# A change to a kernel

A Trainium2 kernel in raw Bass. Each change is traced through the code before it is run; then its result is given, and at the end why.

## The inputs

From the reference program:

~~~python
D_MODEL = 1024
BATCH = 1
SEQ = 512
DEPTH = 1
N_MEM = 256
MIX_WIDTH = D_MODEL
DA_WIDTH = MIX_WIDTH // 2
CV_WIDTH = MIX_WIDTH - DA_WIDTH
DA_HEADS = 4
DA_VDIM = DA_WIDTH // DA_HEADS
DA_QKDIM = DA_VDIM // 2
ROT_DIM = DA_QKDIM // 4
ROPE_THETA = 500000.0
Q_BLOCK = 128
CV_KERNEL = 31
X_HEADS = 4
X_HEAD_DIM = D_MODEL // X_HEADS
D_FF = 2816
FFN_KERNEL = 3
EPS = 1e-6
Q_COLS = DA_HEADS * 2 * DA_QKDIM
K_COLS = DA_HEADS * 2 * DA_QKDIM
V_COLS = DA_HEADS * DA_VDIM
CV_COLS = 2 * CV_WIDTH
IN_COLS = Q_COLS + K_COLS + V_COLS + CV_COLS
SB_HEADS = 8
SB_HEAD_DIM = 128
SB_WIDTH = SB_HEADS * SB_HEAD_DIM
SB_BLOCK = 128
GDN_HEADS = 8
GDN_HEAD_DIM = 128
GDN_WIDTH = GDN_HEADS * GDN_HEAD_DIM
GDN_CONV = 4
GDN_CHUNK = 64
PEER_HEADS = 8
PEER_N_KEYS = 128
PEER_N_EXPERTS = PEER_N_KEYS * PEER_N_KEYS
PEER_D_KEY = 256
PEER_HALF = PEER_D_KEY // 2
PEER_TOPK = 16
PEER_TOKEN_BLOCK = 128
IN_WIDTH = 3 * SB_WIDTH + 3 * GDN_WIDTH + GDN_WIDTH + 2 * GDN_HEADS + 2 * D_MODEL
def setup_inputs(seed=0):
    out = dict(first_inputs(seed))
    for name, value in second_inputs(seed + 1).items():
        if name != "x":
            out[name + "_2"] = value
    return out
def setup_inputs(seed=0):
    import zlib
    import numpy as np
    out = dict(_drawn_inputs(seed))
    spreads = {}
    factors = {'subln_g': 3.09,
     'cv_ln_g': 3.518,
     'cv_ln_b': 3.933,
     'norm_cross_g': 8.0,
     'norm_mem_g': 7.666,
     'norm_ffn_g': 2.794,
     'mix_norm_w_2': 2.962,
     'sb_q_norm_w_2': 25.807,
     'sb_k_norm_w_2': 25.842,
     'gdn_out_norm_w_2': 15.914,
     'ffn_norm_w_2': 26.24}
    for name, (base, spread) in spreads.items():
        noise = np.random.default_rng([zlib.crc32(name.encode()), seed]).standard_normal(out[name].shape)
        drawn = base * np.exp(spread * noise) if base else spread * noise
        out[name] = __import__('jax').numpy.asarray(drawn.astype(out[name].dtype))
    for name, factor in factors.items():
        out[name] = (out[name] * factor).astype(out[name].dtype)
    return out
~~~

## The kernel

This version passes the check below. Parts that the changes do not touch are left out, as marked.

~~~python
import math
from contextlib import ExitStack
import numpy as np
import concourse.bass as bass
from concourse import mybir
P = 128
F32 = mybir.dt.float32
F32R = mybir.dt.float32r
U32 = mybir.dt.uint32
I32 = mybir.dt.int32
ALU = mybir.AluOpType
ACT = mybir.ActivationFunctionType
AX = mybir.AxisListType.X
D = 1024
S = 512
KB = D // P
TB = S // P
# ... lines 18 to 21 left out
FFB = 2816 // P
NH2 = 8
GROUPS = 16
EARLY = 12
BESIDE = (1, 1, 1, 2, 2, 2, 2, 5)
LATE = GROUPS - EARLY
# ... lines 28 to 31 left out
for _name, _n in (("ident", P), ("ones", P), ("swap", P), ("causal", P), ("low", P), ("ups", P), ("upi", P),
# ... lines 33 to 45 left out
TILE = {}
_at = 0
for _name, _n in (("in_u", 8), ("in_qk", 8), ("in_v", 4), ("mk", 8), ("mv", 8), ("out", 8), ("cq", 8), ("co", 8), ("up", 44),
                  ("down", 22), ("sb_qk", 16), ("sb_v", 8), ("gate_sb", 8), ("branch_sb", 8), ("ba", 1), ("gdn_qkv", 24),
                  ("z", 8), ("gate_gdn", 8), ("branch_gdn", 8), ("out2", 8), ("wq", 16), ("peer", 16 * GROUPS)):
    TILE[_name] = _at
    _at += _n
N_TILES = _at
# ... lines 54 to 59 stand in the diff
    _gate = 0 <= _t - TILE["gate_sb"] < 8
    _z = 0 <= _t - TILE["z"] < 8
    _u = 0 <= _t - TILE["in_u"] < 8
# ... lines 63 to 66 left out
def constants():
    c = np.zeros((P, N_CONST), np.float32)
    r = np.arange(P)
# ... lines 70 to 72 left out
    put("ident", np.eye(P))
    put("ones", 1.0)
    swap = np.zeros((P, P))
# ... lines 76 to 80 left out
    put("causal", np.where(r[None, :] <= r[:, None], 0.0, NEG))
    put("low", r[:, None] > r[None, :])
    put("ups", r[:, None] < r[None, :])
    put("upi", r[:, None] <= r[None, :])
    levels = np.zeros((P, 7, P))
# ... lines 86 to 89 left out
    put("levels", levels.reshape(P, -1))
    put("iota", r[None, :])
    freq = np.float32(500000.0) ** (-np.arange(0, 16, 2, dtype=np.float32) / np.float32(16))
    col = np.zeros(P)
# ... lines 94 to 100 left out
        self.eng, self.sem, self.n = eng, sem, 0
# ... lines 102 to 105 left out
class Side:
    def __init__(self, eng, sems, barrier_name, others):
        self.eng, self.sems = eng, sems
        self.n = {}
        self.phase, self.me, self.others = 0, barrier_name, others
    def wait(self, name, k=1):
        self.n[name] = self.n.get(name, 0) + k
        self.eng.wait_ge(self.sems(name), self.n[name])
    def at(self, name, value):
        if value > 0:
            self.eng.wait_ge(self.sems(name), value)
# ... lines 117 to 125 left out
    def meet(self):
        self.arrive()
        for o in self.others:
            self.eng.wait_ge(self.sems(o), self.phase)
def build(nc, a, first=True, second=True):
    with ExitStack() as ctx:
        sem_of = {}
        def sems(name):
            if name not in sem_of:
                sem_of[name] = ctx.enter_context(nc.semaphore(name))
            return sem_of[name]
# ... lines 137 to 152 left out
        def C(name, i=0, n=None):
            o, w = CONSTS[name]
            return cst[:, o + i:o + i + (n or w)]
# ... lines 156 to 167 left out
        B = {}
# ... lines 169 to 207 left out
        def emptied(E, t):
            E.eng.wait_ge(sems(f"bank_free{BANK[t]}"), BEFORE_IN_BANK[t] + 1)
        def empties(ins, t):
            ins.then_inc(sems(f"bank_free{BANK[t]}"), 1)
        def bank(t, w=S):
# ... lines 213 to 216 left out
        def square(E, x, w=S, ready="sq_ready"):
            i = E.made("sq")
            E.at("sq_used", i - 3)
            nc.scalar.activation(sq[:, i % 4, 0:w], x, ACT.Square).then_inc(sems(ready), 1)
# ... lines 221 to 238 left out
        def norm_act(E, groups, nk, src, nt=TB, split=False, squared=False, when=None, **_):
# ... lines 240 to 250 left out
        def small(n, m, at=0):
# ... lines 252 to 264 left out
        def sum_block(E, first, g=0, nt=TB):
# ... lines 266 to 274 left out
        def norm_pe(E, groups, nk, src, nt=TB, summed=False, **_):
# ... lines 276 to 281 left out
        def spread_pe(E, w=S):
# ... lines 283 to 287 left out
        def norm_dve(E, chain, groups, nk, src, gain, scale, nt=TB, split=None, dst=None, each="lo_ready"):
# ... lines 289 to 296 left out
        def root_dve(E, chain, groups, nk, scale, nt=TB, rows=False):
# ... lines 298 to 314 left out
        def diagonal(E, g, nt=TB):
# ... lines 316 to 348 left out
        def norm_beside_pe(E, b, k, at=3):
# ... lines 350 to 357 left out
        def norm_beside_dve(E, chain, b, groups, nk, src, gain, scale, dst, at=3, rows=False):
# ... lines 359 to 369 left out
        def hi_part(E, H, w=S):
# ... lines 371 to 373 left out
        def lo_part(E, what, w=S, name="lo_ready"):
# ... lines 375 to 378 left out
        X = lambda g, k: xT[:, k, :]
# ... lines 380 to 414 left out
        G = [{}, {}]
# ... lines 416 to 424 left out
        def second_pe(E, products, products_and_sums, parts_ready, one_tile, rows_tile, turn, h_hi, h_lo):
            pe = E.eng
            y_hi, y_lo = (lambda k: B["yH"][:, k, :]), (lambda k: B["yL"][:, k, :])
            def both_sums():
                E.at("var_ready", E.made("norm"))
                E.made("norm")
                E.eng.wait_ge(sems("both_used"), 2 * KB)
# ... lines 432 to 456 left out
            for n in range(8):
                rows_tile(TILE["sb_v"] + n, n % 4, y_hi, y_lo, [ps[m] for m in SBV_BANKS[n // 4]],
                          first=lambda m: value_bank_free(n // 4, m),
                          ready=lambda j: norm_beside_pe(E, n, 6 * j, 3), done="sbv_row")
# ... lines 461 to 469 left out
            def sb_sums(h, kb):
                E.at("sb_L", 3 * h + 3 - min(kb, 2))
                E.at("sb_la", 3 * h - min(kb, 2))
                mm = nc.tensor.matmul(sb_in(0, kb), C("low"), B["Lp"][:, offs[kb]:offs[kb] + qw[kb]],
# ... lines 474 to 481 left out
            one_tile(TILE["gate_sb"], h_hi, h_lo)
# ... lines 483 to 485 left out
            one_tile(TILE["gate_sb"] + 1, h_hi, h_lo)
            for h in range(NH2 + 1):
# ... lines 488 to 500 left out
                if h < 5 or h == NH2:
                    one_tile(TILE["gate_sb"] + min(h + 2, 7), h_hi, h_lo)
            products("branch_sb", 8, lambda k: B["oH"][:, k, :], lambda k: B["oL"][:, k, :],
                     ready=lambda k: E.eng.wait_ge(sems("sb_o_parts"), k + 1))
            E.arrive()
            products("ba", 1, h_hi, h_lo)
            emptied(E, TILE["ba"])
# ... lines 508 to 510 left out
            products("gdn_qkv", 8, h_hi, h_lo)
            E.wait("g_ready")
            pe.matmul(ps[6][:, 0:32], C("upi"), B["ga"][:, 1], start=True, stop=True)
# ... lines 514 to 516 left out
            tiles_beside_norm("gdn_qkv", 16)
            def turned(tb, c):
                if tb == 0:
# ... lines 520 to 525 stand in the diff
                for x in range(4):
                    mm = turn(ps[1][:, col(x)], B["gv"][:, 4 * c + x, ts])
                mm.then_inc(sems("gd_turned"), 1)
            def decays():
                for y in range(2):
                    E.wait("gd_diag")
                    pe.matmul(ps[4 + y][:, :], ones, dg[:, y, :], start=True, stop=True).then_inc(sems("gd_rows"), 1)
            def grams(tb, c):
                ts = slice(tb * P, (tb + 1) * P)
                for x in range(4):
                    pe.matmul(ps[2][:, col(x)], B["gk"][:, 4 * c + x, ts], B["gk"][:, 4 * c + x, ts], start=True, stop=True)
                for x in range(4):
                    mm = pe.matmul(ps[3][:, col(x)], B["gk"][:, 4 * c + x, ts], B["gq"][:, 4 * c + x, ts], start=True, stop=True)
                mm.then_inc(sems("gd_kk"), 1)
            E.at("rb_used", E.n["made rb"])
# ... lines 541 to 557 stand in the diff
                        turned(tb, c)
                    if c == 0:
                        one_tile(TILE["z"] + 2 * tb, h_hi, h_lo)
# ... lines 561 to 569 stand in the diff
                    for x in range(4):
                        mm = pe.matmul(ps[X_BANK[c]][:, col(x)], g["N"][:, x], g["T"][:, x] if lv else ident,
                                       start=True, stop=True)
                    mm.then_inc(sems("gd_X"), 1)
                def updates(lv, c):
                    g = G[c]
                    E.wait("gd_Xc")
                    if lv < LEVELS - 1:
                        for x in range(4):
                            mm = pe.matmul(ps[Y_BANK[c]][:, col(x)], g["R"][:, x], g["X"][:, x], start=True, stop=True)
                        mm.then_inc(sems("gd_Y"), 1)
                    for x in range(4):
                        mm = pe.matmul(ps[X_BANK[c]][:, col(x)], g["X"][:, x], g["R"][:, x], start=True, stop=True)
                    mm.then_inc(sems("gd_YT"), 1)
                off_blocks(0, 0)
                E.eng.wait_ge(sems("gd_kw"), 2 * tb + 2)
                one_tile(TILE["z"] + 2 * tb + 1, h_hi, h_lo)
# ... lines 587 to 592 stand in the diff
                        off_blocks(lv, c)
                    for c in range(2):
                        updates(lv, c)
                emptied(E, TILE["z"] + 2 * tb + 1)
                for c in range(2):
                    for x in range(4):
                        mm = pe.matmul(ps[c][:, col(x)], B["gk"][:, 4 * c + x, ts], B["state"][:, 4 * c + x], start=True, stop=True)
                    mm.then_inc(sems("gd_kS"), 1)
                for c in range(2):
                    g = G[c]
# ... lines 603 to 606 left out
                for c in range(2):
                    g = G[c]
                    E.wait("gd_vc")
                    for x in range(4):
# ... lines 611 to 616 stand in the diff
            E.arrive()
            tiles_beside_norm("gate_gdn", spread=2)
            products("branch_gdn", 8, lambda k: B["goH"][:, k, :], lambda k: B["goL"][:, k, :],
                     ready=lambda k: E.eng.wait_ge(sems("gz_done"), k + 1))
            E.arrive()
            products("out2", 8, h_hi, h_lo, ready=lambda k: E.wait("merged_parts"))
            def beside_wq(b, k):
                if b == 0:
                    E.wait("gain_ready")
                elif b == 1 and k == 6:
                    sum_added(E)
                elif b == 3 and k == 6:
                    spread_pe(E)
            for b in range(16):
                one_tile(TILE["wq"] + b, lambda k: B["gH"][:, k, :], lambda k: B["gL"][:, k, :],
                         ready=lambda k: beside_wq(b, k))
            E.meet()
            t0 = TILE["peer"]
# ... lines 635 to 642 left out
            def turn_slots(tb):
                E.at("slots_copied", 3 * tb)
# ... lines 645 to 649 left out
            for u in range(32):
                if u + 1 < 32:
                    key_scores(u + 1)
                for _ in range(BESIDE[u % 8]):
                    one_tile(t0 + n, h_hi, h_lo)
                    n += 1
# ... lines 656 to 662 stand in the diff
                E.at("gb_copied", i - 3)
                for x in range(4):
                    mm = pe.matmul(ps[2 + r][:, x * P:(x + 1) * P], B["gated"][:, r, x], B["onehot"][:, r, x],
                                   start=True, stop=True)
                mm.then_inc(sems("gb_product"), 1)
# ... lines 668 to 674 stand in the diff
                one_tile(t, lambda k: B["pzH"][:, z, k, :], lambda k: B["pzL"][:, z, k, :],
                         ready=None if group is None else lambda k: E.at("pz_ready", 8 * group + k + 1))
            t0 += 8 * EARLY
            for g in range(LATE):
                for e in range(8):
                    one_tile(t0 + e, h_hi, h_lo)
                for d in range(8):
                    v_tile(t0 + 8 + d, 0, None if d else g)
                t0 += 16
            for i in range(EARLY):
                for d in range(8):
                    v_tile(t0 + d, (i + 1) % 2, None if d else LATE + i)
                t0 += 8
            E.meet()
        def second_act(E, eng, copy_tiles, squares_behind):
# ... lines 690 to 698 left out
            emptied(E, TILE["sb_qk"] + 6)
            emptied(E, TILE["sb_qk"] + 7)
# ... lines 701 to 705 left out
            emptied(E, TILE["sb_qk"] + 14)
            emptied(E, TILE["sb_qk"] + 15)
# ... lines 708 to 718 left out
            E.meet()
# ... lines 720 to 741 left out
            for b in range(8):
                emptied(E, TILE["gate_sb"] + b)
                act.activation(B["merged"][:, b, :], B["merged"][:, b, :], ACT.Sigmoid).then_inc(sems("sb_gate"), 1)
            E.meet()
# ... lines 746 to 755 left out
            for i in range(24):
# ... lines 757 to 764 left out
                emptied(E, TILE["gdn_qkv"] + i)
                to = B[("gq", "gk", "gv")[i // 8]][:, i % 8, :]
                act.activation(to, to, ACT.Silu).then_inc(sems("g_silu"), 1)
                if i >= 8 and i % 8 == 1:
                    root_act(E, 8 * TB)
            bank4 = lambda m: ps[m][:, :].rearrange("p (x t) -> p x t", x=4)
            for tb in range(TB):
# ... lines 772 to 781 stand in the diff
                for lv in range(1, LEVELS):
                    for c in range(2):
                        E.eng.wait_ge(sems("gd_X"), 14 * tb + 2 * lv + c + 1)
                        act.activation(G[c]["X"], bank4(X_BANK[c]), ACT.Copy).then_inc(sems("gd_Xc"), 1)
                for c in range(2):
                    E.wait("gd_v")
                    act.activation(G[c]["X"], bank4(2 + c), ACT.Copy).then_inc(sems("gd_vc"), 1)
            E.meet()
            for b in range(8):
# ... lines 791 to 794 left out
                for g in spread_beside(b, 3):
                    E.eng.wait_ge(sems("gz"), g + 1)
                    act.activation(B["goH"][:, g, :], B["gq"][:, g, :], ACT.Copy).then_inc(sems("hi_ready"), 1)
# ... lines 798 to 801 left out
            E.meet()
# ... lines 803 to 810 left out
            E.meet()
            t0 = TILE["peer"]
            def early_gelu(n):
                t, slot = t0 + n, n % 4
                tile_ready(E, t)
                E.at(f"spilled{slot}", 16 * (n // 4))
                act.activation(sq[:, slot, :], bank(t), ACT.Gelu).then_inc(sems(f"bank_free{BANK[t]}"), 1)
                emptied(E, t)
                eng.dma_start(acts[n], sq[:, slot, :]).then_inc(sems(f"spilled{slot}"), 16)
            def keep_slots(tb):
                for c in range(3):
                    E.wait("slots_turned")
                    act.activation(B["slots"][:, c, tb * P:(tb + 1) * P], ps[4 + c][:, 0:P], ACT.Copy).then_inc(sems("slots_copied"), 1)
            n = 0
            for u in range(32):
                for b in range(BESIDE[u % 8]):
                    if b == 3:
                        E.wait("tk_centred")
                        act.activation(B["cv"][:], B["cv"][:], ACT.Exp, scale=st[:, 0, 40 + u // 8:41 + u // 8]).then_inc(sems("tk_exp"), 1)
                    early_gelu(n)
                    n += 1
# ... lines 832 to 838 stand in the diff
                    i = 8 * j + r
                    E.eng.wait_ge(sems("gb_product"), i + 1)
                    if r == 0:
# ... lines 842 to 848 stand in the diff
                eng.dma_start(gates[j].rearrange("p e t -> p (e t)"), stage.rearrange("p e t -> p (e t)")).then_inc(
                    sems(f"stage_out{j % 2}"), 16)
            for jj in range(2):
                E.eng.wait_ge(sems(f"stage_out{jj}"), 16 * (TG // 2))
            for b in range(4):
                E.eng.wait_ge(sems(f"spilled{b}"), 16 * 2 * EARLY)
            E.meet()
            t0 += 8 * EARLY
            by_group = gates.rearrange("g p (n e) t -> n p g (e t)", e=8)
            for g in range(LATE):
                E.at("pz_v", 8 * g)
                eng.dma_start(B["Gt"][:].rearrange("p g e t -> p g (e t)"), by_group[g + EARLY]).then_inc(sems("gates_in"), 16)
                for e in range(8):
                    n = 8 * g + e
                    tile_ready(E, t0 + e)
                    E.at("pz_v", n - 1)
                    act.activation(sq[:, e % 2, :], bank(t0 + e), ACT.Gelu).then_inc(sems(f"bank_free{BANK[t0 + e]}"), 1)
# ... lines 866 to 870 left out
                t0 += 16
            gh = gates.rearrange("g p (n f e) t -> n f p g (e t)", f=2, e=4)
            ah = acts.rearrange("(n f e) p t -> n f p e t", f=2, e=4)
            def load_half(i, f):
                E.eng.wait_ge(sems("pz_v"), 8 * (LATE + i - 1) + 4 * f + 4)
# ... lines 876 to 879 left out
            for i in range(EARLY):
                for e in range(8):
                    E.eng.wait_ge(sems("pz_v"), 8 * (LATE + i) + e + 1)
                    act.activation(B["pzH"][:, (i + 1) % 2, e, :], tmp[:, e % 4, :], ACT.Copy).then_inc(sems("pz_hi"), 1)
                    if i + 1 < EARLY and e % 4 == 3:
                        load_half(i + 1, e // 4)
            E.meet()
        def second_dve(E, eng, chain, add_tiles):
# ... lines 888 to 892 left out
            E.meet()
# ... lines 894 to 896 left out
            for h in range(NH2 + 1):
                if h < NH2:
                    E.wait("sb_t")
                    for m, o, i in parts:
# ... lines 901 to 908 left out
                        v.tensor_tensor(B["Lp"][:, d], B["Lp"][:, d], C("ups"), ALU.mult).then_inc(sems("sb_L"), 1)
                if h >= 2:
                    output_lo(h - 2)
                if h >= 1:
                    for kb in reversed(range(TB)):
# ... lines 914 to 916 left out
                        v.tensor_tensor(w_d, w_d, C("ups"), ALU.mult).then_inc(sems("sb_am"), 1)
# ... lines 918 to 933 left out
            wide = lambda ap: ap.unsqueeze(1).to_broadcast(bc)
            def decay_blocks(tb, c):
                gs = lambda m: B["ga"][:, m, tb, 4 * c:4 * c + 4].unsqueeze(2).to_broadcast(bc)
                E.at("gd_rows", 2 * (2 * tb + c))
                v.tensor_tensor(d4(0), wide(C("upi")), gs(1), ALU.mult).then_inc(sems("gd_diag"), 1)
                v.tensor_tensor(d4(1), wide(ident), gs(0), ALU.mult).then_inc(sems("gd_diag"), 1)
# ... lines 940 to 948 left out
            for i in range(24):
# ... lines 950 to 961 left out
                elif i == 23:
                    decay_blocks(0, 0)
                t = TILE["gdn_qkv"] + i
                to = B[("gq", "gk", "gv")[i // 8]][:, i % 8, :]
# ... lines 966 to 974 left out
            bank4 = lambda m: ps[m][:, :].rearrange("p (x t) -> p x t", x=4)
            for tb in range(TB):
                ts = slice(tb * P, (tb + 1) * P)
                gs = lambda m, c: B["ga"][:, m, tb, 4 * c:4 * c + 4].unsqueeze(2).to_broadcast(bc)
                def next_level(c, lv):
                    g = G[c]
                    v.tensor_tensor(g["N"], g["LT"], wide(C("levels", lv * P, P)), ALU.mult).then_inc(sems("gd_N"), 1)
# ... lines 982 to 1003 stand in the diff
                    for c in range(2):
                        g = G[c]
                        E.eng.wait_ge(sems("gd_X"), 14 * tb + 2 * lv + c + 1)
                        if lv == 0:
                            v.tensor_tensor(g["T"], wide(ident), bank4(X_BANK[c]), ALU.subtract).then_inc(sems("gd_T"), 1)
                            v.tensor_tensor(g["R"], wide(ident), g["N"], ALU.subtract).then_inc(sems("gd_R"), 1)
                            E.at("gd_R", 14 * tb + c + 1)
                        if lv < LEVELS - 1:
                            next_level(c, lv + 1)
                    for c in range(2 if lv else 0):
                        g = G[c]
                        if lv < LEVELS - 1:
                            E.wait("gd_Y")
                            v.tensor_tensor(g["T"], g["T"], bank4(Y_BANK[c]), ALU.subtract).then_inc(sems("gd_T"), 1)
                        E.wait("gd_YT")
                        v.tensor_tensor(g["R"], g["R"], bank4(X_BANK[c]), ALU.subtract).then_inc(sems("gd_R"), 1)
                for c in range(2):
                    g = G[c]
# ... lines 1022 to 1031 stand in the diff
                    v.tensor_tensor(st8, st8, bank4(6 + c), ALU.add).then_inc(sems("gd_end"), 1)
            E.meet()
            def gated_lo(g):
                E.wait("hi_ready")
                v.tensor_tensor(B["goL"][:, g, :], B["gq"][:, g, :], B["goH"][:, g, :].bitcast(F32), ALU.subtract).then_inc(sems("gz_done"), 1)
            for b in range(8):
                norm_beside_dve(E, chain, b, at=2, rows=True, **NORMS["gdn"])
                for g in spread_beside(b, 2):
# ... lines 1040 to 1043 left out
                    emptied(E, TILE["z"] + g)
                    v.tensor_tensor(B["gq"][:, g, :], B["gq"][:, g, :], xT[:, g, :], ALU.mult).then_inc(sems("gz"), 1)
# ... lines 1046 to 1050 left out
            for b in range(8):
                t = TILE["branch_gdn"] + b
                tile_ready(E, t)
                emptied(E, TILE["gate_gdn"] + b)
                empties(v.tensor_tensor(tmp[:, b % 4, :], bank(t), B["gg"][:, b, :], ALU.mult), t)
                emptied(E, t)
# ... lines 1057 to 1060 left out
            E.meet()
# ... lines 1062 to 1064 left out
            root_dve(E, chain, 1, KB, norm["scale"])
            chain(v.tensor_copy(st[:, 0, 40:40 + TB], small(3, TB)))
            diagonal(E, 0)
            spread_out(E, 0, KB, norm["src"], norm["gain"], S, norm["split"], None, norm["each"], [])
            E.meet()
            u8 = lambda o: slice(8 * o, 8 * o + 8)
            for u in range(32):
# ... lines 1072 to 1100 left out
                for c in range(2):
                    E.at("tk_expert", 3 * tb + c)
                    chain(v.tensor_tensor(eq, B["cf"][:, c].rearrange("p h s -> p (h s)").unsqueeze(2).to_broadcast([P, P, 16]),
                                          C("iota", 0, 16).unsqueeze(1).to_broadcast([P, P, 16]), ALU.is_equal))
# ... lines 1105 to 1109 left out
                v.tensor_tensor(cvs, cvs, B["eg"][:, 3, 0:8].unsqueeze(2).to_broadcast([P, 8, 16]), ALU.subtract).then_inc(sems("tk_centred"), 1)
                E.wait("tk_exp")
                chain(v.tensor_reduce(B["eg"][:, 3, 8:16], cvs, AX, ALU.add))
# ... lines 1113 to 1119 stand in the diff
                    at = lambda c, x: B["slots"][:, c, 4 * i + x:4 * i + x + 1]
                    E.at("gb_product", i - 3)
                    v.tensor_tensor(B["onehot"][:, r % 4], C("iota").unsqueeze(1).to_broadcast(bc),
                                    B["slots"][:, 0, 4 * i:4 * i + 4].unsqueeze(2).to_broadcast(bc), ALU.is_equal)
                    for x in range(4):
                        ins = v.tensor_scalar(B["gated"][:, r % 4, x], C("iota"), at(1, x), at(2, x), ALU.is_equal, ALU.mult)
                    ins.then_inc(sems("gb_rows"), 1)
            E.meet()
            t0 = TILE["peer"] + 8 * EARLY
            by_tg = lambda ap: ap.rearrange("p (g t) -> p g t", g=TG)
            for g in range(LATE):
                E.eng.wait_ge(sems("gates_in"), 16 * g + 16)
                for e in range(9):
                    n = 8 * g + e
                    if e < 8:
                        emptied(E, t0 + e)
                        E.at("pz_ready", n - 3 if e >= 4 else 8 * g)
                        v.tensor_tensor(by_tg(tmp[:, e % 4, :]), by_tg(sq[:, e % 2, :]), B["Gt"][:, :, e, :],
                                        ALU.mult).then_inc(sems("pz_v"), 1)
                    if e >= 1:
# ... lines 1140 to 1153 stand in the diff
                    if z is None:
                        continue
                    m = 8 * (LATE + z) + e
                    if e < 8:
                        E.eng.wait_ge(sems(f"half_in{e // 4}"), 32 * (z + 1))
                        E.at("pz_ready", m - 3)
                        if e == 0:
                            tile_ready(E, t0 + 8 * (z - 2) + 7)
                        v.tensor_tensor(by_tg(tmp[:, e % 4, :]), by_tg(B["Ga"][:, e, :]), B["Gt"][:, :, e, :],
                                        ALU.mult).then_inc(sems("pz_v"), 1)
                    if e >= 1:
                        E.eng.wait_ge(sems("pz_hi"), m)
# ... lines 1166 to 1172 stand in the diff
            return Side(eng, sems, f"{me}_idle", [f"{o}_idle" for o in ENGINES if o != me])
        @block.sync
        def _(sp):
            x_blocks = a["xT"].rearrange("(n k p) t -> n p k t", p=P, k=2)
            for n in range(KB // 2):
# ... lines 1178 to 1198 left out
        def _(pe):
            E = side(pe, "pe")
            def three(out, t, H, L, k, start, stop):
                c = slice(P * k, P * k + P)
# ... lines 1203 to 1206 left out
            def one_tile(t, H, L, w=S, ready=None):
                pe.wait_ge(sems("weights_lo"), t + 1)
                if BEFORE_IN_BANK[t]:
                    pe.wait_ge(sems(f"bank_free{BANK[t]}"), BEFORE_IN_BANK[t])
                for k in range(8):
                    if ready:
                        ready(k)
                    mm = three(bank(t, w), t, H(k), L(k), k, k == 0, k == 7)
                mm.then_inc(sems("tile_done"), 1)
            def rows_tile(t, n, H, L, to, first=None, ready=None, done=None):
                pe.wait_ge(sems("weights_lo"), t + 1)
                for j in range(2):
                    k, c = 2 * n + j, slice(S * j, S * j + S)
                    hi, lo = wH[:, t % HIS, c], wL[:, t % LOS, c]
                    if ready:
# ... lines 1222 to 1237 left out
            def products(name, n, H, L, w=S, at=0, ready=None):
                t0 = TILE[name] + at
# ... lines 1240 to 1246 left out
            h_hi = lambda k: hH[:, k, :]
            h_lo = lambda k: hL[:, k, :]
            pe.wait_ge(sems("consts_in"), 32)
            if first:
# ... lines 1251 to 1273 left out
                for n in range(4):
                    rows_tile(TILE["in_v"] + n, n, h_hi, h_lo, [ps[m] for m in V_BANK],
                              first=lambda m: emptied(E, TILE["in_qk"] + m + 4 if m >= 2 else TILE["in_u"] + 6),
                              ready=lambda j: exchange(6 + n) if n < 2 and j else None)
# ... lines 1278 to 1359 left out
                for b in range(8):
                    one_tile(TILE["cq"] + b, lambda k: B["xH"][:, k, :], lambda k: B["xL"][:, k, :],
                             ready=lambda k: beside_cq(b, k))
                E.wait("rows_kept")
                for u in range(17):
                    if u == 0:
                        emptied(E, TILE["cq"] + 6)
                        emptied(E, TILE["cq"] + 7)
# ... lines 1368 to 1390 left out
                E.meet()
                products("co", 8, h_hi, h_lo)
                def beside_up(b, k):
# ... lines 1394 to 1397 left out
                    elif b == 1 and k == 6:
                        spread_pe(E)
                    elif b == UNSCALED:
                        parts_ready(k)
                for b in range(44):
                    hi, lo = ((lambda k: B["fH"][:, k, :]), (lambda k: B["fL"][:, k, :])) if b < UNSCALED else (h_hi, h_lo)
                    one_tile(TILE["up"] + b, hi, lo, ready=lambda k: beside_up(b, k))
                E.arrive()
                t0 = TILE["down"]
# ... lines 1407 to 1413 stand in the diff
                            E.at("down_taken", d - 1)
                        mm = three(ps[3 + d % 2][:, :], t, B["zH"][:, f, :], B["zL"][:, f, :], k, f == 0, f == FFB - 1)
                        if k == 7:
                            mm.then_inc(sems("tile_done"), 1)
                        elif f == FFB - 1:
                            mm.then_inc(sems("down"), 1)
            if second:
                second_pe(E, products, products_and_sums, parts_ready, one_tile, rows_tile, turn, h_hi, h_lo)
            else:
                E.meet()
        @block.scalar
        def _(eng):
# ... lines 1426 to 1436 left out
            def squares_behind(name):
                for b in range(KB):
                    emptied(E, TILE[name] + b)
                    square(E, xT[:, b, :], ready="sq_early" if b < KB - 1 else "sq_ready")
            if first:
                E.wait("lam_sums", 2)
                act.activation(sc[:, 2:4], sc[:, 0:2], ACT.Exp).then_inc(sems("lam_exp"), 1)
                for k in range(KB):
                    eng.wait_ge(sems(f"x_in{k // 2}"), 16)
                    square(E, xT[:, k, :], ready="sq_early" if k < KB - 1 else "sq_ready")
                root_act(E, TB)
                for k in range(KB):
# ... lines 1449 to 1572 left out
                tile_ready(E, TILE["down"] + 20)
# ... lines 1574 to 1585 left out
        def _(eng):
            E = side(eng, "dve")
            chain = Chain(eng, sems("dve_step"))
# ... lines 1589 to 1600 left out
            if first:
# ... lines 1602 to 1782 left out
                def add_down(d):
                    if d % 4 == 3:
                        tile_ready(E, TILE["down"] + (22 * (d + 1)) // 8 - 1)
                    else:
                        E.wait("down")
# ... lines 1788 to 1825 left out
                v.tensor_scalar(small(1, TB), small(0, TB), 1.0 / D, EPS, ALU.mult, ALU.add).then_inc(sems("var_ready"), 1)
                inverse_root(rf)
                chain(v.scalar_tensor_tensor(out=small(4, TB), in0=small(0, TB, TB), scalar=1.0 / D, in1=rf, op0=ALU.mult, op1=ALU.mult))
# ... lines 1829 to 1839 left out
                X = lambda g, k: xT[:, k, :]
                spread_out(E, 0, KB, X, lambda g, k: ss[:, 1, k:k + 1], S, HS, None, "h_ready", [])
                spread_out(E, 0, KB, X, lambda g, k: PM("norm_final", k), S, None, X, "x_normed", [])
                if not second:
                    E.meet()
            if second:
                second_dve(E, eng, chain, add_tiles)
def pack(w):
    k, m = w.shape
    return w.reshape(k // P, P, m // P, P).transpose(2, 1, 0, 3).reshape(m // P, P, k)
def columns(v, n):
    return np.asarray(v).reshape(n, P).T
def first_weights(i):
    w_in, ckv, up, down = i["w_in"][0], i["w_ckv"][0], i["w_up"][0], i["w_down"][0]
# ... lines 1854 to 1860 stand in the diff
def parameters(i):
    one = lambda v, n: columns(v, n)
    taps = lambda w, n: np.asarray(w).reshape(w.shape[0], n, P).transpose(2, 1, 0).reshape(P, -1)
    rows = lambda v: np.broadcast_to(np.asarray(v).reshape(1, -1), (P, np.asarray(v).size))
# ... lines 1865 to 1871 left out
    return np.concatenate(got, 1)
def second_weights(i):
    w = i["w_in_2"][0]
    ba = np.concatenate([w[:, 7168:7184], np.zeros((D, P - 16), w.dtype)], 1)
    u = i["peer_u_2"][0].reshape(GROUPS, 8, P, KB, P).transpose(0, 1, 4, 3, 2).reshape(GROUPS, 8, P, D)
    d = i["peer_v_2"][0].reshape(GROUPS, 8, P, KB, P).transpose(0, 3, 2, 1, 4).reshape(GROUPS, 8, P, D)
    peer = [u[:EARLY].reshape(-1, P, D), np.concatenate([u, d], 1)[EARLY:].reshape(-1, P, D), d[:EARLY].reshape(-1, P, D)]
    rows = lambda w, n: w.reshape(4, 2, P, n, S).transpose(3, 0, 2, 1, 4).reshape(4 * n, P, D)
# ... lines 1880 to 1882 left out
def laid_out(i):
    keys = np.stack([i["peer_keys1_2"][0], i["peer_keys2_2"][0]], 1)
    return {
        "weights": np.concatenate(first_weights(i) + second_weights(i)),
        "consts": constants(),
        "params": np.ascontiguousarray(parameters(i)),
        "xT": np.ascontiguousarray(i["x"][0].T),
        "memT": np.ascontiguousarray(i["mem"][0].T),
        "pos": np.ascontiguousarray(i["positions"][0]),
        "keys": np.ascontiguousarray(keys.transpose(0, 1, 3, 2).reshape(2 * NH2, P, P)),
    }
def kernel(**inputs):
    import concourse.bacc as bacc
    from concourse.bass_utils import run_bass_kernel_spmd
    arrays = laid_out({k: np.asarray(v) for k, v in inputs.items()})
# ... lines 1898 to 1900 left out
    a["out"] = nc.dram_tensor("out_xT", (D, S), F32, kind="ExternalOutput").ap()
    a["gates"] = nc.dram_tensor("gates", (TG, P, P, 32), F32, kind="Internal").ap()
    a["acts"] = nc.dram_tensor("acts", (8 * EARLY, P, S), F32, kind="Internal").ap()
    build(nc, a)
    r = run_bass_kernel_spmd(nc, [{f"in_{k}": v for k, v in arrays.items()}], core_ids=[0])
    return np.ascontiguousarray(r.results[0]["out_xT"].T)[None]
~~~

## The check

Each version is built for the chip and then run in the instruction-level simulator with its race detector on. The run must end, and the outputs must be finite and agree with the reference within bounds. A version can fail by a data race, a semaphore race, a deadlock, NaN or inf, wrong values, a read of memory that it has not written, or a refusal by the build. The simulator fills memory that was never written with NaN and refuses most reads of bytes that still belong to an earlier tile.

## Change 1, to the kernel above

~~~diff
--- before.py
+++ after.py
@@ -54,6 +54,8 @@
 RAWS, HIS, LOS = 3, 3, 2
 UNSCALED = 6
 UP_SPREAD = 1 + 1 + 4 + 1
+DOWN = [(_d, _f) for _f0, _f1 in ((0, 16), (16, FFB)) for _d in (0, 1) for _f in range(_f0, _f1)]
+DOWN += [(_d, _f) for _d in range(2, KB) for _f in range(FFB)]
 BANK, BEFORE_IN_BANK = [], []
 for _t in range(N_TILES):
     _down, _conv = 0 <= _t - TILE["down"] < 22, 0 <= _t - TILE["gdn_qkv"] < 24
@@ -520,6 +522,7 @@
                     for t in (21, 22) if c == 0 else ():
                         emptied(E, TILE["gdn_qkv"] + t)
                     E.eng.wait_ge(sems("g_silu"), 20 + 4 * c)
+                E.at("gd_vb", 2 * tb + c)
                 ts = slice(tb * P, (tb + 1) * P)
                 for x in range(4):
                     turn(ps[0][:, col(x)], B["gk"][:, 4 * c + x, ts])
@@ -541,17 +544,12 @@
             for tb in range(TB):
                 ts = slice(tb * P, (tb + 1) * P)
                 for c in range(2):
-                    g = G[c]
-                    E.at("gd_setup", 2 * tb + c)
-                    if c:
+                    if tb or c:
                         turned(tb, c)
+                        E.at("gd_oc", 2 * tb)
                         decays()
+                        E.at("gd_setup", 2 * tb + c)
                         grams(tb, c)
-                    elif tb:
-                        turned(tb, c)
-                        grams(tb, c)
-                        E.at("gd_end", 2 * tb)
-                        decays()
                     else:
                         decays()
                         grams(tb, c)
@@ -561,9 +559,6 @@
                 def off_blocks(lv, c):
                     g = G[c]
                     E.wait("gd_N")
-                    if lv == 0 and c == 1:
-                        E.eng.wait_ge(sems("gd_setup"), 2 * tb + 2)
-                        emptied(E, TILE["z"] + 2 * tb)
                     if lv:
                         E.wait("gd_T")
                         E.at("gd_R", 14 * tb + 2 * (lv - 1) + c + 1)
@@ -587,6 +582,8 @@
                 off_blocks(0, 1)
                 for c in range(2):
                     off_blocks(1, c)
+                    if c == 0:
+                        emptied(E, TILE["z"] + 2 * tb)
                     updates(1, c)
                 for lv in range(2, LEVELS):
                     for c in range(2):
@@ -611,6 +608,8 @@
                         pe.matmul(ps[4 + c][:, col(x)], B["state"][:, 4 * c + x], g["er"][:, x], start=True, stop=False)
                         mm = pe.matmul(ps[4 + c][:, col(x)], g["X"][:, x], g["aT"][:, x], start=False, stop=True)
                     mm.then_inc(sems("gd_o"), 1)
+                for c in range(2):
+                    g = G[c]
                     for x in range(4):
                         mm = pe.matmul(ps[6 + c][:, col(x)], g["kw"][:, x], g["X"][:, x], start=True, stop=True)
                     mm.then_inc(sems("gd_S"), 1)
@@ -656,7 +655,8 @@
                 if u % 8 == 0 and u:
                     turn_slots(u // 8 - 1)
             turn_slots(3)
-            E.meet()
+            one_tile(t0 + n, h_hi, h_lo)
+            n += 1
             def gate_products(i):
                 r = i % 4
                 E.eng.wait_ge(sems("gb_rows"), i + 1)
@@ -668,7 +668,11 @@
             for i in range(2 * TG):
                 gate_products(4 * i)
                 gate_products(4 * i + 1)
-                one_tile(t0 + n, h_hi, h_lo, ready=lambda k: gate_products(4 * i + k // 3 + 1) if k in (3, 6) else None)
+                if n < 8 * EARLY:
+                    one_tile(t0 + n, h_hi, h_lo, ready=lambda k: gate_products(4 * i + k // 3 + 1) if k in (3, 6) else None)
+                else:
+                    gate_products(4 * i + 2)
+                    gate_products(4 * i + 3)
                 n += 1
             E.arrive()
             def v_tile(t, z, group):
@@ -772,10 +776,10 @@
                 for c in range(2):
                     g = G[c]
                     E.eng.wait_ge(sems("gd_rows"), 2 * (2 * tb + c) + 1)
-                    E.at("gd_end", 2 * tb)
                     act.activation(g["er"], bank4(4), ACT.Exp).then_inc(sems("gd_er"), 1)
                     E.wait("gd_dT")
                     act.activation(g["X"], g["X"], ACT.Exp).then_inc(sems("gd_dTe"), 1)
+                for c in range(2):
                     if tb == 0 and c == 0:
                         E.eng.wait_ge(sems("x_kept"), 16)
                     copy_tiles("z", 1, lambda _: xT[:, 2 * tb + c, :], at=2 * tb + c, func=ACT.Silu)
@@ -832,7 +836,8 @@
                 if u % 8 == 0 and u:
                     keep_slots(u // 8 - 1)
             keep_slots(3)
-            E.meet()
+            early_gelu(n)
+            n += 1
             for j in range(TG):
                 stage = B["stage"][:, j % 2]
                 for r in range(8):
@@ -842,7 +847,7 @@
                         E.at(f"stage_out{j % 2}", 16 * (j // 2))
                     act.activation(stage[:, :, 4 * r:4 * r + 4].rearrange("p e t -> p t e"),
                                    ps[2 + r % 4][:, :].rearrange("p (t e) -> p t e", t=4), ACT.Copy).then_inc(sems("gb_copied"), 1)
-                    if r % 4 == 3:
+                    if r % 4 == 3 and n < 8 * EARLY:
                         early_gelu(n)
                         n += 1
                 E.eng.wait_ge(sems("gb_copied"), 8 * j + 8)
@@ -982,22 +987,22 @@
                 for c in range(2):
                     g = G[c]
                     h = slice(4 * c, 4 * c + 4)
-                    if tb or c:
-                        decay_blocks(tb, c)
                     E.wait("gd_er")
                     chain(v.tensor_tensor(g["X"], bank4(4), gs(2, c), ALU.subtract))
                     v.tensor_scalar(g["X"], g["X"], 0.0, None, ALU.min).then_inc(sems("gd_dT"), 1)
                     E.wait("gd_turned")
                     v.tensor_tensor(g["kw"], bank4(0), gs(6, c), ALU.mult).then_inc(sems("gd_kw"), 1)
-                    chain(v.tensor_tensor(g["vb"], bank4(1), gs(0, c), ALU.mult))
-                    chain(v.tensor_tensor(g["er"], g["er"], B["gq"][:, h, ts], ALU.mult))
+                    v.tensor_tensor(g["vb"], bank4(1), gs(0, c), ALU.mult).then_inc(sems("gd_vb"), 1)
+                    v.tensor_tensor(g["er"], g["er"], B["gq"][:, h, ts], ALU.mult)
+                    E.wait("gd_dTe")
+                    E.eng.wait_ge(sems("gd_rows"), 2 * (2 * tb + c) + 2)
+                    chain(v.tensor_tensor(g["LT"], g["X"], bank4(5), ALU.mult))
+                    if c == 0:
+                        decay_blocks(tb, 1)
                     E.wait("gd_kk")
-                    E.wait("gd_dTe")
-                    chain(v.tensor_tensor(g["LT"], bank4(2), g["X"], ALU.mult))
                     chain(v.tensor_tensor(g["aT"], bank4(3), g["X"], ALU.mult))
-                    chain(v.tensor_tensor(g["aT"], g["aT"], wide(C("upi")), ALU.mult))
-                    E.eng.wait_ge(sems("gd_rows"), 2 * (2 * tb + c) + 2)
-                    v.tensor_tensor(g["LT"], g["LT"], bank4(5), ALU.mult).then_inc(sems("gd_setup"), 1)
+                    v.tensor_tensor(g["LT"], g["LT"], bank4(2), ALU.mult)
+                    v.tensor_tensor(g["aT"], g["aT"], wide(C("upi")), ALU.mult).then_inc(sems("gd_setup"), 1)
                     E.wait("gd_setup")
                     next_level(c, 0)
                 for lv in range(LEVELS):
@@ -1022,10 +1027,14 @@
                     E.wait("gd_kS")
                     chain(v.tensor_tensor(g["N"], bank4(c), gs(8, c), ALU.mult))
                     v.tensor_tensor(g["N"], g["N"], g["vb"], ALU.add).then_inc(sems("gd_rhs"), 1)
+                if tb + 1 < TB:
+                    decay_blocks(tb + 1, 0)
                 for c in range(2):
                     h = slice(4 * c, 4 * c + 4)
                     E.wait("gd_o")
-                    chain(v.tensor_copy(B["gq"][:, h, ts], bank4(4 + c)))
+                    v.tensor_copy(B["gq"][:, h, ts], bank4(4 + c)).then_inc(sems("gd_oc"), 1)
+                for c in range(2):
+                    h = slice(4 * c, 4 * c + 4)
                     E.wait("gd_S")
                     st8 = B["state"][:, h]
                     chain(v.tensor_tensor(st8, st8, gs(7, c), ALU.mult))
@@ -1113,7 +1122,7 @@
                 chain(v.reciprocal(B["eg"][:, 3, 16:24], B["eg"][:, 3, 8:16]))
                 v.tensor_tensor(B["eg"][:, 2].rearrange("p (h s) -> p h s", h=8), cvs,
                                          B["eg"][:, 3, 16:24].unsqueeze(2).to_broadcast([P, 8, 16]), ALU.mult).then_inc(sems("tk_expert"), 1)
-            E.meet()
+            E.eng.wait_ge(sems("slots_copied"), 12)
             for j in range(TG):
                 for r in range(8):
                     i = 8 * j + r
@@ -1140,14 +1149,14 @@
                         E.eng.wait_ge(sems("pz_hi"), n)
                         v.tensor_tensor(B["pzL"][:, 0, e - 1, :], tmp[:, (e - 1) % 4, :], B["pzH"][:, 0, e - 1, :].bitcast(F32),
                                         ALU.subtract).then_inc(sems("pz_ready"), 1)
-                for d in range(8):
+                for d in range(8 if g < LATE - 1 else 0):
                     t = t0 + 8 + d
                     tile_ready(E, t)
                     empties(v.tensor_tensor(xT[:, d, :], xT[:, d, :], bank(t), ALU.add), t)
                 t0 += 16
             def early_group(i, z):
                 for e in range(9):
-                    if i is not None and e < 8:
+                    if e < 8:
                         t = t0 + 8 * i + e
                         tile_ready(E, t)
                         empties(v.tensor_tensor(xT[:, e, :], xT[:, e, :], bank(t), ALU.add), t)
@@ -1166,7 +1175,7 @@
                         v.tensor_tensor(B["pzL"][:, (z + 1) % 2, e - 1, :], tmp[:, (e - 1) % 4, :],
                                         B["pzH"][:, (z + 1) % 2, e - 1, :].bitcast(F32), ALU.subtract).then_inc(sems("pz_ready"), 1)
             for z in range(EARLY + 1):
-                early_group(z - 1 if z else None, z if z < EARLY else None)
+                early_group(z - 1, z if z < EARLY else None)
             E.meet()
         ENGINES = ("pe", "act", "dve")
         def side(eng, me):
@@ -1407,7 +1416,7 @@
                 for t in range(t0, t0 + 22):
                     pe.wait_ge(sems("weights_lo"), t + 1)
                     for k in range(8):
-                        d, f = divmod(8 * (t - t0) + k, FFB)
+                        d, f = DOWN[8 * (t - t0) + k]
                         if d == 0:
                             E.eng.wait_ge(sems("z_parts"), f + 1)
                         if f == 0 and d >= 2:
@@ -1854,7 +1863,8 @@
     u = pack(w_in[:, 1536:])
     ups = pack(up)
     pairs = lambda t, n: np.stack([t[:n], t[n:]], 1).reshape(2 * n, P, D)
-    downs = down.reshape(FFB, P, 8, P).transpose(2, 0, 1, 3).reshape(22, 8, P, P).transpose(0, 2, 1, 3).reshape(22, P, D)
+    blocks = down.reshape(FFB, P, 8, P).transpose(2, 0, 1, 3)
+    downs = np.stack([blocks[d, f] for d, f in DOWN]).reshape(22, 8, P, P).transpose(0, 2, 1, 3).reshape(22, P, D)
     rows = lambda w, n: w.reshape(4, 2, P, n, S).transpose(3, 0, 2, 1, 4).reshape(4 * n, P, D)
     return [pairs(u, 4), pack(w_in[:, :1024]), rows(w_in[:, 1024:1536], 1), pack(ckv[:, :D]), rows(ckv[:, D:], 2), pack(i["w_out"][0]), pack(i["w_cq"][0]),
             pack(i["w_co"][0]), pairs(ups, FFB), downs]
~~~

### Trace

1. Hunks in order.
- `DOWN` list: new order of the (d, f) blocks of the down product.
- `turned`: adds `E.at("gd_vb", 2*tb+c)` before `ps[0]`/`ps[1]`.
- PE head of the tb loop: `gd_setup` now gates only `grams`; `decays` waits `gd_oc >= 2*tb`; the wait `E.at("gd_end", 2*tb)` is gone.
- `off_blocks`: loses `gd_setup` and `emptied(z+2tb)`; the latter moves before `updates(1, 0)`.
- PE tail: both `gd_o` groups come before both `gd_S` groups (`ps[6+c]`).
- PEER: the PE, ACT and DVE `meet` is removed, one early tile moves forward, and guards on `n < 8 * EARLY` appear.
- ACT: `gd_end` wait removed before `er`; the z copies come after both exps.
- DVE: setup reordered, `decay_blocks` moved, `gd_vb` and `gd_oc` increments added, state updates after both copies.
- DVE: `slots_copied >= 12` replaces the meet; the last late group's adds move into `early_group(-1, 0)`.
- Host: `downs` stacked in `DOWN` order.

2. Down product. Does each bank still get a whole group? The indices run d0 f0-15 (0-15), d1 f0-15 (16-31), d0 f16-21 (32-37), d1 f16-21 (38-43), then d2 from 44. d0 uses `ps[3]` and d1 `ps[4]`, so the open groups sit in different banks, which the Trainium skill's PSUM page permits. The ends are 37 (k=5) and 43 (k=3), both incrementing `down`, as `add_down` expects for d=0 and d=1. d=3 ends at 87 (k=7), tile 10, which matches `22*4//8 - 1 = 10`. d0 waits `z_parts` up to 22 before d1 reads f16. The host stack uses the same list. Closed.

3. `turned(tb, 1)` against c=0's reads. Banks 0 and 1 are read by `kw` and then `vb`; the latter carries `.then_inc(sems("gd_vb"), 1)`. The Trainium skill calls VectorE strict FIFO, and `gd_vb = 2tb+1` therefore covers `kw` too. For tb=1, c=0 the value 2 was reached in tb=0, and the kS reads of banks 0 and 1 precede `gd_rhs`. The PE wait for that is presumably in the left-out lines 603-606. No fault shows.

4. `decays` for c=1. Who still reads `ps[4]` and `ps[5]` of c=0? ACT's `er` and DVE's subtraction read bank 4; `chain(LT = X * bank4(5))` reads bank 5. `decay_blocks(tb, 1)` comes after that chained instruction, and PE waits `gd_diag` before each matmul. Inside it, `E.at("gd_rows", 4*tb+2)` frees `dg`. For tb=1, c=0, `decay_blocks(1, 0)` waits `gd_rows` 4, which tb=0 reaches, and PE waits `gd_oc` 2, after both copies out of banks 4 and 5. Ordered.

5. `grams`. Banks 2 and 3 are read by `aT * bank4(3)` and `LT * bank4(2)`, both ahead of the `gd_setup` increment. `E.at("gd_setup", 2*tb+c)` stands before `grams`. The DVE arithmetic: LT is chained, aT is chained, the LT multiply follows, the aT multiply increments, and the own wait on `gd_setup` precedes `next_level`. The result is the same product. Closed.

6. ACT's `er` without `gd_end`. The last reader of `er` is the `gd_o` matmul. `gd_rows >= 4*tb+1` follows PE's `gd_oc >= 2*tb`, which follows `gd_o`. Closed. DVE rewrites `g["X"]` only after its own two `gd_S` waits, so PE's reads are over.

7. The state and banks 6 and 7. At tb=0 PE writes `ps[6+c]` with `gd_S`, and DVE does per c: `E.wait("gd_S")`, `chain(st8 * gs(7,c))`, then `st8 + bank4(6 + c)` with `gd_end`. At tb=1 PE's own next steps are `turned(1,0)` with `gd_vb >= 2`; `gd_oc >= 2`; `decays` with `gd_diag` 5 and 6; `gd_setup >= 2`; `grams`; then `one_tile(TILE["z"] + 2)`. Which bank does that tile write? The BANK table's lines are left out, so the code must bound it. At that point `ps[0]`/`ps[1]` hold `turned(1,0)`, `ps[2]`/`ps[3]` the grams and `ps[4]`/`ps[5]` the decays, none waited for by PE as read. A `start` write to any of 0-5 would destroy them or collide with DVE's and ACT's reads. The placement is unchanged from the passing code, so z+2tb lies in bank 6 or 7.

8. What orders DVE's read of that bank before this z tile? The old branch had `E.at("gd_end", 2 * tb)` before `decays` and hence before `one_tile`. Now, for tb=1: `gd_vb` 2 comes from tb=0's setup. `gd_oc` 2 comes from the copies, which precede `E.wait("gd_S")` and the adds. `gd_diag` 5 and 6 come from `decay_blocks(1, 0)`, issued before the copies. `gd_setup` 2 is older still. `one_tile` itself waits `weights_lo` and `bank_free`; the z banks are freed by ACT's `copy_tiles("z", ...)`, done in tb=0 before the adds. The weight splitting code is left out, but no weight work appears in the printed part of `second_dve`. So none of the printed waits covers `gd_end`.

9. Size of the gap. After `gd_oc` 2, DVE still has two state multiplies and two adds, with bank 7 read last. PE has two 512-column matmuls and eight 128-column ones before the z tile. The order may hold by time, but no semaphore states it. By the Trainium skill's PSUM page, TensorE writing while VectorE reads one bank and quadrant is a collision. The same hole opens at tb=2 and 3.

10. Could `off_blocks` be the cure or a second fault? It waits `gd_N`, whose tb=1 increments come after the adds, so it is itself covered, and kS's read of `state` likewise. It comes after the z tile, however. The removed `gd_setup` wait in `off_blocks(0,1)` is implied by the second `gd_N`. The moved `emptied(z+2tb)` is safe only if `X_BANK[1]` is not the z bank; that definition is left out.

11. Deadlock in the loop. `gd_diag` for tb+1 is given before DVE waits `gd_o`; `gd_oc` before `gd_S`, which PE issues without it. ACT waits for both c before z, and PE has issued c=1's work before the second z tile. No cycle.

12. PEER. `BESIDE` sums to 16, so 64 tiles, one more is 65, then 31 of 32 trips give 96 with `TG` = 16; ACT's 31 gelus match. All three engines drop the same meet. `gate_products(0)` waits `gb_rows`, behind `slots_copied >= 12`. `early_group(-1, 0)` adds tiles `t0 - 8 + e`, the eight skipped ones; the `pz_ready` values that they depend on are already reached. No fault seen.

13. Weighing. The PEER and down changes hold. The lost `gd_end` order leaves the z tile's PSUM write at tb >= 1 unordered with DVE's `bank4(6 + c)` read. It is met in the second mixer, before any value comparison. The remaining doubt is the unseen bank table. The forecast is a data race on PSUM.

Verdict before the run: it fails with a data race (chance of passing: 24 in 100).

### Result

The version failed with a data race.

~~~text
PsumBankConflict: PSUM bank conflict (core 0): PE WRITE(banks3) and the earlier DVE READ(banks3) both use PSUM bank 7, partitions 0-31, and nothing orders them: the earlier instruction is DVE instruction #1189 and engine PE is only synchronized with DVE instructions through #1185.
Prior Instruction I-25401 : DVE TensorTensor wait:S[dve_step]>=412 out=[dt.float32@sb_state_set+512:[[1024, 128], [1, 512]]] in=[dt.float32@sb_state_set+512:[[1024, 128], [1, 512]], dt.float32@banks3_set+512:[[1024, 128], [1, 512]]] op=AluOpType.add  update:S[gd_end]++1
Current Instruction I-10359 :  PE Matmult wait:S[bank_free7]>=17 out=[dt.float32@banks3_set+512:[[1024, 128], [1, 512]]] in=[dt.float32r@sb_hH_set:[[4096, 128], [1, 512]], dt.float32r@sb_wH_set+1024:[[3072, 128], [1, 128]]] start_tensor_calc=True stop_tensor_calc=False tile_size=(128, 128) tile_position=(0, 0) 
~~~

## Trying a fix

Step 8 found this. DVE #1189, updating `gd_end`, reads bank 7; PE's bank 7 matmul waits `bank_free7` 17. Its synchronization ends at #1185, the second `gd_oc` copy, four instructions earlier. The z tile needs `gd_end` at `2 * tb`; waiting there keeps `turned`, `decays` and `grams` early.

~~~diff
--- before.py
+++ after.py
@@ -556,4 +556,5 @@
                         turned(tb, c)
                     if c == 0:
+                        E.at("gd_end", 2 * tb)
                         one_tile(TILE["z"] + 2 * tb, h_hi, h_lo)
                 def off_blocks(lv, c):
~~~

Two `gd_end` increments per block make `2 * tb` cover both state adds of the previous block, hence the reads of banks 6 and 7, before the tile is written. PE has already issued the `gd_S` products those adds need, so no cycle appears. The remaining risk is a hidden fault: the moved `emptied` depends on unseen `X_BANK` and `Y_BANK`, and the PEER section has lost a meet. Their printed waits look sufficient, so passing is likely. Chance of passing: 86 in 100.

The patched version passed the check.

The run confirms that a wait for both `gd_end` increments per block, placed before the z tile, clears the reported conflict; the patched version was not run on a chip. It cures the fault and adds no wait beyond it: what it gives up is the overlap of that z tile with the previous block's state adds. The `emptied` move and the lost PEER meet passed only with the rest of the change; no run tested them alone.

## Why change 1 failed

The passing kernel had `E.at("gd_end", 2 * tb)` before `decays()`, so the z tile behind it on PE was covered as well. The rule is on the Trainium skill's PSUM page: TensorE writing while VectorE reads one bank and quadrant collides, and the read returns wrong data. With no semaphore between the two, a chip is exposed whenever timing lets them overlap; not run there.

The trace in hindsight. The forecast was right, and by the real cause. Steps 8 and 9 decided it, and they hold: every DVE increment that PE's printed waits before the z tile count comes from work older than the state adds, and `bank_free` counts ACT's copies, which do not wait for those adds.

Step 7 rested on the left-out BANK table and inferred "bank 6 or 7"; the message names bank 7. Steps 3 and 10 leaned on unseen lines, 603-606 and `X_BANK`. The patched version changes nothing there and passes the same check, so those doubts are settled for the simulator, as are the down order of step 2 and the PEER counts of step 12.

To carry over. When a wait is swapped for an earlier increment of the same engine so that work can start sooner, list every later access that the old wait also covered, tiles of an unrelated product included, and check each against the reads and writes that the other engine makes between the new increment and the old one.
